# A change to a kernel

A Trainium2 kernel in raw Bass. Each change is traced through the code before it is run; then its result is given, and at the end why.

## The inputs

From the reference program:

~~~python
D_MODEL = 1024
BATCH = 1
SEQ = 2048
DEPTH = 2
CHUNK = 64
N_META = 16
Q_BLOCK = 128
N_MIXERS = 2
MLA_HEADS = 16
QK_NOPE = 64
QK_ROPE = 32
V_HEAD = 64
Q_LORA = 384
KV_LORA = 256
MLA_WIDTH = MLA_HEADS * V_HEAD
MLA_IN = Q_LORA + KV_LORA + QK_ROPE + MLA_WIDTH
ROPE_BASE = 10000.0
CONV_WIDTH = D_MODEL
CONV_K = 3
CONV_IN = 4 * CONV_WIDTH
DN_ALPHA = (2 * DEPTH) ** 0.25
DN_BETA = (8 * DEPTH) ** -0.25
N_MLA_LAYERS = (DEPTH + 1) // 2
N_CONV_LAYERS = DEPTH // 2
LN_EPS = 1e-5
RMS_EPS = 1e-6
NEG_INF = -1e30
kernel_name = 'chunked_mla_shortconv_deepnorm_trunk'
_drawn_inputs = setup_inputs
def setup_inputs(seed: int = 0) -> dict:
    key = jax.random.key(seed)
    ks = jax.random.split(key, 20)
    f32 = jnp.float32
    nrm = lambda k, shape, s: jax.random.normal(k, shape, f32) * s
    x = nrm(ks[0], (BATCH, SEQ, D_MODEL), 1.0)
    offset = jax.random.randint(ks[1], (BATCH, 1), 0, 8, dtype=jnp.int32) * CHUNK
    positions = (offset + jnp.arange(SEQ, dtype=jnp.int32)[None, :]).astype(jnp.int32)
    meta_tokens = nrm(ks[2], (N_META, D_MODEL), 1.0)
    ln_g = 1.0 + nrm(ks[3], (DEPTH, D_MODEL), 0.02)
    ln_b = nrm(ks[4], (DEPTH, D_MODEL), 0.02)
    mla_w_in = nrm(ks[5], (N_MLA_LAYERS, D_MODEL, MLA_IN), D_MODEL ** -0.5)
    mla_q_norm_g = 1.0 + nrm(ks[6], (N_MLA_LAYERS, Q_LORA), 0.02)
    mla_w_uq = nrm(ks[7], (N_MLA_LAYERS, Q_LORA, MLA_HEADS * (QK_NOPE + QK_ROPE)), Q_LORA ** -0.5)
    mla_kv_norm_g = 1.0 + nrm(ks[8], (N_MLA_LAYERS, KV_LORA), 0.02)
    mla_w_uk = nrm(ks[9], (N_MLA_LAYERS, KV_LORA, MLA_HEADS * QK_NOPE), KV_LORA ** -0.5)
    mla_w_uv = nrm(ks[10], (N_MLA_LAYERS, KV_LORA, MLA_HEADS * V_HEAD), KV_LORA ** -0.5 * DN_BETA)
    mla_w_o = nrm(ks[11], (N_MLA_LAYERS, MLA_WIDTH, D_MODEL), MLA_WIDTH ** -0.5 * DN_BETA)
    conv_w_in = nrm(ks[12], (N_CONV_LAYERS, D_MODEL, CONV_IN), D_MODEL ** -0.5)
    conv_w = nrm(ks[13], (N_CONV_LAYERS, CONV_K, CONV_WIDTH), CONV_K ** -0.5)
    conv_w_out = nrm(ks[14], (N_CONV_LAYERS, CONV_WIDTH, D_MODEL), CONV_WIDTH ** -0.5 * DN_BETA)
    return {'x': x, 'positions': positions, 'meta_tokens': meta_tokens,
            'ln_g': ln_g, 'ln_b': ln_b,
            'mla_w_in': mla_w_in, 'mla_q_norm_g': mla_q_norm_g, 'mla_w_uq': mla_w_uq,
            'mla_kv_norm_g': mla_kv_norm_g, 'mla_w_uk': mla_w_uk, 'mla_w_uv': mla_w_uv,
            'mla_w_o': mla_w_o,
            'conv_w_in': conv_w_in, 'conv_w': conv_w, 'conv_w_out': conv_w_out}
def setup_inputs(seed=0):
    import zlib
    import numpy as np
    out = dict(_drawn_inputs(seed))
    spreads = {}
    factors = {'meta_tokens': 8.0,
     'mla_w_in': 5.577,
     'mla_q_norm_g': 8.0,
     'mla_w_uq': 6.371,
     'mla_kv_norm_g': 8.0,
     'mla_w_uk': 6.791,
     'mla_w_uv': 5.574,
     'mla_w_o': 5.581}
    for name, (base, spread) in spreads.items():
        noise = np.random.default_rng([zlib.crc32(name.encode()), seed]).standard_normal(out[name].shape)
        drawn = base * np.exp(spread * noise) if base else spread * noise
        out[name] = __import__('jax').numpy.asarray(drawn.astype(out[name].dtype))
    for name, factor in factors.items():
        out[name] = (out[name] * factor).astype(out[name].dtype)
    return out
~~~

## The kernel

This version passes the check below. Parts that the changes do not touch are left out, as marked.

~~~python
import concourse.bass as bass
import numpy as np
from concourse import mybir
from collections import namedtuple
from contextlib import ExitStack
F32 = mybir.dt.float32
F32R = mybir.dt.float32r
I32 = mybir.dt.int32
ALU = mybir.AluOpType
ACT = mybir.ActivationFunctionType
AX = mybir.AxisListType.X
P = 128
D = 1024
KD = D // P
SEQ, META = 2048, 16
T = SEQ + META
PAD = P - META
TP = T + PAD
HEADS, NOPE, ROPE, VH = 16, 64, 32, 64
PAIRS = HEADS // 2
QL, KVL = 384, 256
KQ, KKV = QL // P, KVL // P
# ... lines 23 to 27 left out
HALF = 512
NT = SEQ // P
# ... lines 30 to 35 left out
def split_matmul(nc, out, w_hi, w_lo, x_hi, x_lo, start, stop):
    nc.tensor.matmul(out, w_hi, x_hi, start=start, stop=False)
    nc.tensor.matmul(out, w_hi, x_lo, start=False, stop=False)
    return nc.tensor.matmul(out, w_lo, x_hi, start=False, stop=stop)
# ... lines 40 to 43 left out
CA = 258
# ... lines 45 to 61 left out
OUTS = [(kind, g) + o for kind, g in STEPS_P if kind != "p" for o in outputs_of(kind, g)]
# ... lines 63 to 65 left out
STAGE = 8
def stage_slots():
    slot, stores, after, at = [], [0] * STAGE, [], 0
    last, queries_stored = [None] * STAGE, []
# ... lines 70 to 92 left out
    last, loads, free, value = [-1] * 4, [0] * 4, [], []
# ... lines 94 to 111 left out
def load_queries(sp, raw, h, queries, semaphore, parts=range(3)):
# ... lines 113 to 117 left out
def load_values(sp, raw_v, h, v_d, semaphore, parts=range(3)):
    cols = slice(h * VH, h * VH + VH)
# ... lines 120 to 126 left out
def stage_p(nc, own, dram):
    x_a, w_x, w_uk, w_uv, w_uq, pos, constants, ident_d, k_d, kr_d, v_d, queries, z_d, sines_d = dram
    wx_hi, wx_lo, region, rot, stage = own.big_hi, own.big_lo, own.region, own.rot, own.stage
    work, small, w_raw = own.work, own.small, own.w_raw
    stored = own.stored
    with ExitStack() as ctx:
        sb = lambda n, s, d=F32: ctx.enter_context(nc.sbuf_tensor(n, s, d))
        sem = lambda n: ctx.enter_context(nc.semaphore(n))
        x_raw = own.x_raw.rearrange("p (k t) -> p k t", t=CA)
        x_hi, x_lo = sb("p_x_hi", [P, 2, KD, CA], F32R), sb("p_x_lo", [P, 2, KD, CA], F32R)
        means, consts = own.means, own.consts
        g_sb, rc = consts[:, 0:KKV + KQ], consts[:, KKV + KQ:]
        banks = ctx.enter_context(nc.psum_tensor("p_banks", [P, 8, HALF], F32))
# ... lines 140 to 144 left out
        k_hi, k_lo, q_hi, q_lo = first_parts(own)
# ... lines 146 to 412 left out
        def _(pe):
# ... lines 414 to 444 left out
            def make(r):
# ... lines 446 to 466 left out
                else:
                    w = W_SLOT[6 + m]
                    for k in range(KD):
                        last = split_matmul(nc, bank, wx_hi[:, w, k * P:k * P + P], wx_lo[:, w, k * P:k * P + P],
# ... lines 471 to 494 left out
        def _(dve):
# ... lines 496 to 540 left out
            def normalise(g):
                n, first = tiles_of(g), 0 if g < NCA else KKV
                for j in range(n):
                    last = nc.vector.scalar_tensor_tensor(craw[:, j, :], craw[:, j, :], g_sb[:, first + j:first + j + 1], rt, ALU.mult, ALU.mult)
# ... lines 545 to 548 left out
            def take(r):
                dve.wait_ge(made, r + 1)
                stage_free(dve, r)
                if OUTS[r][2] == "r":
                    for table, to in ((0, stage_of(r)), (64, sines_of(r))):
                        for part in (0, 64):
                            last = nc.vector.tensor_tensor(to[part:part + 64], bank_of(r)[part:part + 64], rot[table:table + 64, chunk_cols(OUTS[r][1])], ALU.mult)
# ... lines 556 to 558 left out
            def split_half(g, n):
                dve.wait_ge(xh_done, 2 * g + n + 1)
                part = slice(4 * n, 4 * n + 4)
                ins = nc.vector.tensor_tensor(x_lo[:, g, part], x_raw[:, part, :], x_hi[:, g, part].bitcast(F32), ALU.subtract)
# ... lines 563 to 597 left out
            for kind, g in STEPS_P:
# ... lines 599 to 684 left out
                if chain:
                    latent(g + 1)
# ... lines 687 to 695 stand in the diff
    sizes = [T, 2 * KQ * CA, 6 * CA, 4 * HALF, KD * CA, STAGE * CA]
    arena = ground[:, 0:sum(sizes)]
    rot, work, small, w_raw, x_raw, stage = (arena[:, sum(sizes[:n]):sum(sizes[:n + 1])] for n in range(6))
    raw_v = work[:, 0:(NT + 1) * VH]
    o_b, o_t = (arena[:, at:at + 2 * P + META] for at in (T + (NT + 1) * VH, T + (NT + 1) * VH + 2 * P + META))
    p = arena[:, sum(sizes) - PSLOTS * HALF:].rearrange("p (a b) -> p a b", b=HALF)
# ... lines 702 to 709 stand in the diff
UNITS = len(UNIT_CHUNKS)
RING, MAXCH = 5, 5
# ... lines 712 to 742 left out
SCORES = [(h, u, j, x) for h in range(HEADS) for u in range(UNITS) for j in unit_tiles(u) for x in range(chunk_count(u, j))]
SCORE_AT = {s: n for n, s in enumerate(SCORES)}
PRODUCTS = [(h, u, x) for h in range(HEADS) for u in range(UNITS) for x in range(len(UNIT_CHUNKS[u]))]
TURNED = [(SCORE_AT[h, u, j, x], g) for g, (h, u, x) in enumerate(PRODUCTS) for j in unit_tiles(u) if x < chunk_count(u, j)]
# ... lines 747 to 750 left out
PER_HEAD = len(SCORES) // HEADS
# ... lines 752 to 754 left out
def steps(order):
# ... lines 756 to 758 left out
    last = [letter for letter, late in zip(order, lagging) if late]
    out = []
    for letter in first + list(order) * (HEADS - 1) + last:
# ... lines 762 to 766 left out
WO_PIECES = KD
SUMS_BEFORE = 5
# ... lines 769 to 775 stand in the diff
    k_hi, k_lo, q_hi, q_lo = first_parts(own)
    raw_w = own.work[:, 0:D]
    with ExitStack() as ctx:
        sb = lambda n, s, d=F32: ctx.enter_context(nc.sbuf_tensor(n, s, d))
        sem = lambda n: ctx.enter_context(nc.semaphore(n))
        v = sb("b_v", [P, 2, NT + 1, 2 * VH], F32R)
        pt_hi, pt_lo = sb("b_pt_hi", [P, 2, 8 * P], F32R), sb("b_pt_lo", [P, 2, 8 * P], F32R)
        sizes = [2 * MAXCH, 8, 2 * (NT + 1) * MAXCH, 2 * (NT + 1), 1]
# ... lines 784 to 792 stand in the diff
        keys_loaded = lambda h: 64 * (h - 1) + 16
        queries_loaded = lambda h: 64 * h
        k_split, q_split, v_split, wo_split = sem("b_k_split"), sem("b_q_split"), sem("b_v_split"), sem("b_wo_split")
        scores, m_done, exps = sem("b_scores"), sem("b_m_done"), sem("b_exps")
        t_done, pt_hi_done, pt_split, pv_done = sem("b_t_done"), sem("b_pt_hi_done"), sem("b_pt_split"), sem("b_pv_done")
# ... lines 798 to 808 stand in the diff
            w = unit_width(u)
            return pt[:, g % 2, 0:blocks * w].rearrange("p (c q) -> p c q", q=w)
        raw_gate = raw[:, :].rearrange("p (a t) -> p a t", t=GATE)
        gate_cols = lambda m: slice(m % 4 * GATE, m % 4 * GATE + GATE)
        @block.sync
        def _(sp):
            def next_keys(h):
                if h:
                    sp.wait_ge(q_split, h)
                if h >= 3:
                    sp.wait_ge(gate_out, 16 * (2 * h - 4))
                sp.dma_start(raw[0:64, :], k_d[(h + 1) // 2, 64 * ((h + 1) % 2):64 * ((h + 1) % 2) + 64, :]).then_inc(raw_in, 16)
            def next_queries(h, parts):
                sp.wait_ge(k_split, h + 1)
                load_queries(sp, raw, h + 1, queries, raw_in, parts)
            def next_values(h, parts):
# ... lines 825 to 831 left out
            def next_weights(h):
                sp.wait_ge(v_split, h + 1)
                sp.dma_start(raw_w, w_o[h]).then_inc(raw_v_in, 16)
            def output(n):
                h, u = n // UNITS, n % UNITS
                sp.wait_ge(o_done, n + 1)
                rows = o_d[h // 2, 64 * (h % 2):64 * (h % 2) + 64, :]
                t0 = META + 2 * P * u
                sp.dma_start(rows[:, t0:t0 + 2 * P], o_t[half(n), 0:2 * P]).then_inc(o_out[n % 2], 16)
                if u == 0:
                    sp.dma_start(rows[:, 0:META], o_t[half(n), 2 * P:]).then_inc(o_out[n % 2], 16)
            def sums(h):
                sp.wait_ge(r_done, h + 1)
                sp.dma_start(r_d[h:h + 1, META:T].rearrange("a (j p) -> p (a j)", p=P), r_sb[:, h % 2, 0:NT], allow_slow_non_contiguous=True).then_inc(r_out, 16)
                sp.dma_start(r_d[h:h + 1, 0:META].rearrange("a p -> p a"), r_sb[0:META, h % 2, NT:], allow_slow_non_contiguous=True).then_inc(r_out, 16)
            def last_sums():
                sp.wait_ge(r_copied, 1)
                sp.dma_start(r_d[HEADS - 1:HEADS, META:T].rearrange("a (j p) -> (a j) p", p=P), r_t[0:NT, :]).then_inc(r_out, 16)
# ... lines 850 to 856 stand in the diff
                sp.dma_start(own.meta[:, META_LAST], o_d[KD - 1, :, 0:META]).then_inc(own.meta_in, 16)
            def meta_sums():
                sp.wait_ge(r_out, 32 * HEADS)
                for e in range(2):
                    sp.dma_start(own.meta[64 * e:64 * e + 64, META_SUMS], r_d[HEADS - 2 + e:HEADS - 1 + e, 0:META].to_broadcast([64, META])).then_inc(own.meta_in, 16)
            def ungated(m):
                pair = m // 4
                if m == 0:
                    for s in range(STAGE):
                        sp.wait_ge(stored[s], STORED[s])
                if m % 4 == 0:
                    sp.wait_ge(r_out, 32 * (2 * pair + 2))
                    sp.wait_ge(o_out[0], 16 * same_parity((2 * pair + 2) * UNITS - 2))
                    sp.wait_ge(o_out[1], 16 * same_parity((2 * pair + 2) * UNITS - 1))
                if m:
                    sp.wait_ge(gate_out, 16 * m)
# ... lines 873 to 967 left out
        def _(act):
            act.wait_ge(sums_set, 4)
            for letter, n in SCALAR_STEPS:
                if letter == "E":
                    if n == RING:
                        nc.scalar.activation(v[:, 0, 1:, 0:VH], raw_v_blocks[:, 1:], ACT.Copy).then_inc(first_hi, 1)
                        nc.scalar.activation(v[0:META, 0, 0, 0:VH], raw_v_blocks[0:META, 0], ACT.Copy).then_inc(first_hi, 1)
                    h, u, j, x = SCORES[n]
# ... lines 976 to 979 left out
                    if n == FIRST_STAGED:
                        for s in range(STAGE):
                            act.wait_ge(stored[s], STORED[s])
                    if n >= PSLOTS:
                        act.wait_ge(t_done, TURNED_AT[n - PSLOTS] + 1)
                    nc.scalar.activation(p[0:rows, n % PSLOTS, 0:w], banks[0:rows, n % RING, 0:w], ACT.Exp,
                                         bias=nmax[0:rows, tile % 8:tile % 8 + 1],
                                         accum_out=csum[0:rows, h % 2, j, x:x + 1]).then_inc(exps, 1)
                elif letter == "H":
# ... lines 989 to 994 stand in the diff
                    act.wait_ge(t_done, n + 1)
                    if g >= 2:
                        act.wait_ge(pv_done, g - 1)
                    nc.scalar.activation(turned(pt_hi, g, u, nb)[:, :, tile_columns(u, j)], tb[:, n % 2, 0:nb, 0:rows], ACT.Copy).then_inc(pt_hi_done, 1)
                else:
                    w = unit_width(n)
                    act.wait_ge(pv_done, UNIT_ENDS[n] + 1)
# ... lines 1002 to 1007 stand in the diff
                    if n and n % PER_HEAD == 0:
                        pe.wait_ge(q_split, h)
                    if n >= RING:
                        pe.wait_ge(exps, n - RING + 1)
# ... lines 1012 to 1014 left out
                    split_matmul(nc, banks[0:rows, n % RING, 0:w], q_hi[:, h % 2, t0:t0 + rows], q_lo[:, h % 2, t0:t0 + rows],
                                 k_hi[:, h % 2, k0:k0 + w], k_lo[:, h % 2, k0:k0 + w], True, True).then_inc(scores, 1)
                elif letter == "T":
                    if n == LAST_SUMS_AT:
                        pe.wait_ge(r_done, HEADS)
                        nc.tensor.transpose(banks[0:NT + 1, 0, 0:P], r_sb[:, (HEADS - 1) % 2, :], ident[:, :]).then_inc(r_turned, 1)
                    if n == 0:
                        pe.wait_ge(tb_set, 1)
                    s, _ = TURNED[n]
                    _, u, j, x = SCORES[s]
                    rows = tile_tokens(j)[1]
                    pe.wait_ge(exps, s + 1)
# ... lines 1027 to 1029 left out
                    for c, (_, keys, _) in enumerate(tile_blocks(u, j, x)):
                        last = nc.tensor.transpose(tb[0:keys, n % 2, c, 0:rows], p[0:rows, s % PSLOTS, col:col + keys], ident[0:rows, 0:rows])
# ... lines 1032 to 1037 stand in the diff
                            pe.wait_ge(first_split, 2)
                        else:
# ... lines 1040 to 1043 left out
                    part_of = lambda c: slice(P if n in UNIT_ENDS and c == len(blocks) - 1 else 0,
                                              2 * P + META if blocks[c][1] == META and u == 0 else 2 * P)
                    pe.wait_ge(pt_hi_done, LAST_TURNED[n] + 1)
                    for c, (k0, keys, vb) in enumerate(blocks):
                        nc.tensor.matmul(ob[:, part_of(c)], v[:, h % 2, vb, :], turned(pt_hi, n, u, len(blocks))[:, c, part_of(c)],
                                         start=(x == 0 and c == 0), stop=False)
                    pe.wait_ge(pt_split, LAST_TURNED[n] + 1)
                    for c, (k0, keys, vb) in enumerate(blocks):
# ... lines 1052 to 1057 stand in the diff
            def then(ins):
# ... lines 1059 to 1064 stand in the diff
                    dve.wait_ge(r_out, 32 * (h - 1))
                nc.vector.reduce_sum(r_sb[:, h % 2, 0:NT], csum[:, h % 2, 0:NT, :], axis=AX)
                then(nc.vector.reduce_sum(r_sb[:, h % 2, NT:], csum[:, h % 2, NT:, 0:1], axis=AX))
                nc.vector.reciprocal(r_sb[:, h % 2, :], r_sb[:, h % 2, :]).then_inc(r_done, 1)
            for letter, n in VECTOR_STEPS:
                if letter == "M":
                    if n == RING:
                        nc.vector.memset(tb[:, :, :, :], 0.0).then_inc(tb_set, 1)
                    if n == RING + 3:
                        dve.wait_ge(first_hi, 2)
                        nc.vector.tensor_tensor(v[:, 0, 1:, VH:], raw_v_blocks[:, 1:], v[:, 0, 1:, 0:VH].bitcast(F32), ALU.subtract).then_inc(first_split, 1)
                        nc.vector.tensor_tensor(v[0:META, 0, 0, VH:], raw_v_blocks[0:META, 0], v[0:META, 0, 0, 0:VH].bitcast(F32), ALU.subtract).then_inc(first_split, 1)
                    h, u, j, x = SCORES[n]
                    if n % PER_HEAD == RING + 3 and h:
                        inverse_sums(h - 1)
                    rows, w, chunks = tile_tokens(j)[1], sum(b[1] for b in tile_blocks(u, j, x)), chunk_count(u, j)
                    tile, bank = TILE_NUMBER[h, u, j], banks[:, n % RING]
                    dve.wait_ge(scores, n + 1)
# ... lines 1083 to 1085 left out
                    ins = nc.vector.tensor_reduce(top, bank[0:rows, 0:w], AX, ALU.max, negate=(chunks == 1))
                    if chunks == 1:
                        ins.then_inc(m_done, 1)
                    elif x == chunks - 1:
                        then(ins)
# ... lines 1091 to 1096 stand in the diff
                    _, u, j, x = SCORES[s]
                    nb, rows = len(tile_blocks(u, j, x)), tile_tokens(j)[1]
                    hi, lo = (turned(pt, g, u, nb)[:, :, tile_columns(u, j)] for pt in (pt_hi, pt_lo))
                    dve.wait_ge(pt_hi_done, n + 1)
                    nc.vector.tensor_tensor(lo, tb[:, n % 2, 0:nb, 0:rows], hi.bitcast(F32), ALU.subtract).then_inc(pt_split, 1)
                else:
                    w = unit_width(n)
                    dve.wait_ge(o_copied, n + 1)
                    if n >= 2:
                        dve.wait_ge(o_out[n % 2], 16 * same_parity(n - 2))
                    nc.vector.tensor_tensor(o_t[half(n), 0:w], ob[0:64, 0:w], o_b[half(n), 0:w], ALU.add).then_inc(o_done, 1)
NTC = TP // P
def half_stats(nc, y, stats, half):
    nc.vector.bn_stats(stats[:, 6 * half:6 * half + 6], y[:, half * HALF:half * HALF + HALF])
# ... lines 1111 to 1124 left out
LAG_C = 1
LAST_C = NTC - 1
WD = 344
# ... lines 1128 to 1133 left out
KH = KD // 2
# ... lines 1135 to 1166 left out
SPLIT_BEHIND = {5: range(0, 3), 6: range(3, 4), 2: range(4, 7), 7: range(7, 10), 4: range(10, 12), 3: range(12, 16)}
def add_matmul(nc, out, w_hi, w_lo, x_hi, x_lo, start, stop):
# ... lines 1169 to 1175 stand in the diff
        sb = lambda n, s, d=F32: ctx.enter_context(nc.sbuf_tensor(n, s, d))
        sem = lambda n: ctx.enter_context(nc.semaphore(n))
# ... lines 1178 to 1180 left out
        small, tiles = sb("c_small", [P, 9 * P]), sb("c_tiles", [P, 6 * D])
        ht_all, gb_all, stats = sb("c_ht", [P, 2 * KD * P]), sb("c_ln", [P, 2 * D]), sb("c_stats", [P, 2, 24])
        cu, taps = sb("d_cu", [P, 2 * WD]), sb("d_taps", [P, 3 * KD])
        gt_hi, gt_lo = (part(gt, n * 2 * KD * P, 2 * KD * P).rearrange("p (a k t) -> p a k t", a=2, t=P) for n in range(2))
        g_in = g_tiles[:, :].bitcast(F32).rearrange("p (a k t) -> p a k t", a=3, t=P)
        last_in, z_in, r_in = (part(small, n * 3 * P, 3 * P).rearrange("p (a t) -> p a t", t=P) for n in range(3))
        rows, y = ([part(tiles, (2 * i + n) * D, D) for i in range(3)] for n in range(2))
        ht, gb_ln = ht_all[:, :].rearrange("p (a k t) -> p a k t", a=2, t=P), gb_all[:, :].rearrange("p (a c) -> p a c", c=D)
        h_raw = part(ground, 0, KD * 2 * WD).rearrange("p (k t) -> p k t", t=2 * WD)
        h_sum = part(ground, KD * 2 * WD, 3 * KH * WD).rearrange("p (s k t) -> p s k t", s=3, t=WD)
        as_pair = lambda a: a.rearrange("p (g k c) -> p g k c", g=2, k=2)
        w_raw = [as_pair(part(ground, KD * 2 * WD + 3 * KH * WD, 4 * KH * P)), as_pair(part(tiles, 0, 2 * D))]
        w_sum = [a.rearrange("p (s c) -> p s c", s=4) for a in (part(tiles, 4 * D, 2 * D), gb_all[:, :])]
        u = part(small, 0, 3 * WD).rearrange("p (a t) -> p a t", t=WD)
        gate_b, s = part(tiles, 2 * D, 2 * WD), part(tiles, 2 * D + 2 * WD, 2 * WD)
        y_d = part(ht_all, 0, 2 * DSTEP).rearrange("p (a t) -> p a t", t=DSTEP)
        w_places = {m: (big, 2 * n * KH * P) for n, m in enumerate(FIRST_USE[:6])}
        w_places[FIRST_USE[6]] = (gt, 2 * KH * WD)
        w_hi, w_lo = ({m: part(a, at + n * KH * P, KH * P) for m, (a, at) in w_places.items()} for n in range(2))
# ... lines 1200 to 1206 stand in the diff
        e_y, e_rows, e_gb = (a.rearrange("p (a c) -> p a c", c=D) for a in (part(tiles, 0, 2 * D), part(tiles, 4 * D, 2 * D), gb_all[:, :]))
        e_stats = stats[:, 0]
        e_ps = lambda par, half: banks[:, (6, 2)[par] + half]
        y_ps = lambda i, half: banks[:, 2 * (i % 2) + half]
        h_ps = lambda i, half: banks[:, 4 + 2 * (i % 2 if i < LAST_C else 1) + half]
        BANK = {m: n for m, n in zip((1, 6, 7, 4, 2, 5, 3), ((2, 5), (2, 5), (2, 5), (2, 5), (4, 1), (3, 0), (3, 0)))}
        bank = lambda n, m: banks[:, BANK[m][n % 2], 0:WD]
# ... lines 1214 to 1216 left out
        weighted, gated, gt_hi_done, gt_split = sem("c_weighted"), sem("c_gated"), sem("c_gt_hi_done"), sem("c_gt_split")
        wo_done, last_done, y_done, th_done, ht_done = sem("c_wo_done"), sem("c_last_done"), sem("c_y_done"), sem("c_th_done"), sem("c_ht_done")
# ... lines 1219 to 1233 left out
        gated_raw = lambda i: g_in[:, i % 3, 0:KD - 1] if i else meta[:, 0:KD - 1]
        last_raw = lambda i: last_in[:, i % 3] if i else meta[:, META_LAST]
# ... lines 1236 to 1260 left out
        def _(sp):
# ... lines 1262 to 1396 left out
            for half in range(2):
                cols = slice(half * HALF, half * HALF + HALF)
                sp.wait_ge(e_last_affined, half + 1)
                sp.dma_start(out[SEQ - P:SEQ, cols], e_y[:, 1, cols]).then_inc(e_rows_out[1], 16)
# ... lines 1401 to 1403 left out
        def _(act):
            def gate_hi(i):
                n = tokens(i)[1]
# ... lines 1407 to 1415 stand in the diff
                nc.scalar.activation(stats[0:n, i % 2, 16:17], stats[0:n, i % 2, 14:15], ACT.Abs_reciprocal_sqrt).then_inc(rooted, 1)
            def turn(i):
                n = tokens(i)[1]
                if i >= 2:
                    act.wait_ge(ht_out[i % 2], 16 * (i // 2))
                for half in range(2):
                    act.wait_ge(th_done, 2 * i + half + 1)
                    nc.scalar.activation(ht[:, i % 2, 4 * half:4 * half + 4, 0:n],
                                         h_ps(i, half).rearrange("p (k t) -> p k t", t=P)[:, :, 0:n], ACT.Copy).then_inc(ht_done, 1)
                act.wait_ge(ht_done, 2 * i + 2)
                act.dma_start(h_t_d[:, :, at_row(i):at_row(i) + n].rearrange("k p t -> p k t"), ht[:, i % 2, :, 0:n]).then_inc(ht_out[i % 2], 16)
# ... lines 1427 to 1539 left out
                    later_hi(i, par)
            later_root(NTE // 2 - 1, 0)
# ... lines 1542 to 1547 stand in the diff
                for half in range(2):
                    if i >= 2:
                        pe.wait_ge(y_done, 2 * (i - 2) + half + 1)
                    cols = slice(half * HALF, half * HALF + HALF)
                    for k in range(KD):
                        last = split_matmul(nc, y_ps(i, half)[0:n], gt_hi[:, i % 2, k, 0:n], gt_lo[:, i % 2, k, 0:n],
                                            wo_hi[:, k, cols], wo_lo[:, k, cols], k == 0, k == KD - 1)
                    last.then_inc(wo_done, 1)
            def project_last(i):
                pe.wait_ge(gt_split, 2 * i + 2)
                pe.wait_ge(y_done, 2 * (i - 2) + 2)
                for k in range(KD):
                    for half in range(2):
                        cols = slice(half * HALF, half * HALF + HALF)
                        last = split_matmul(nc, y_ps(i, half), gt_hi[:, i % 2, k], gt_lo[:, i % 2, k],
                                            wo_hi[:, k, cols], wo_lo[:, k, cols], k == 0, k == KD - 1)
                    last.then_inc(last_done, 1)
                    if k == KD - 2:
                        turn(i - LAG_C)
            def turn(i):
                n = tokens(i)[1]
                pe.wait_ge(affined, i + 1)
                before = i - 2 if i < LAST_C else i - 1
                for half in range(2):
                    if i >= 2:
                        pe.wait_ge(ht_done, 2 * before + half + 1)
                    for b in range(4):
                        k = half * 4 + b
                        last = nc.tensor.transpose(h_ps(i, half)[:, b * P:b * P + n], y[i % 3][0:n, k * P:k * P + P], ident[0:n, 0:n])
# ... lines 1577 to 1586 stand in the diff
                pe.wait_ge(w_split, W_AT[n, m])
                if n % PER_PASS == 0:
                    pe.wait_ge(h_split, 7 * p + FIRST_USE.index(m) + 1)
                if n < 2 and m in (1, 2, 5):
                    at = BANK[m][n]
                    if at < 4:
                        pe.wait_ge(y_done, 2 * (LAST_C if at < 2 else LAST_C - 1) + 2)
                    else:
                        pe.wait_ge(ht_done, 2 * (LAST_C - 2) + 2)
# ... lines 1596 to 1605 left out
                for k in range(KH):
                    cols = slice(k * P, k * P + P)
                    last = add_matmul(nc, bank(n, m), w_hi[m][:, cols], w_lo[m][:, cols], h_hi[m][:, k], h_lo[m][:, k],
# ... lines 1609 to 1615 left out
            with pe.Fori(0, NTE // 2) as i:
                for par in range(2):
                    t = i * 2 + par
                    pe.wait_ge(e_gt_split, t + 3)
                    for half in range(2):
                        pe.wait_ge(e_y_done, t * 2 + (half + 1))
                        for k in range(KD):
                            piece = half * KD + k
                            pe.wait_ge(e_w_split, piece + 1)
                            last = split_matmul(nc, e_ps(par, half), e_gt_hi[:, par, k * P:k * P + P], e_gt_lo[:, par, k * P:k * P + P],
                                                e_hi[piece], e_lo[piece], k == 0, k == KD - 1)
                        last.then_inc(e_wo_done, 1)
        @block.vector
        def _(dve):
            steps = [0]
            def then(ins):
                steps[0] += 1
                ins.then_inc(dve_step, 1)
                dve.wait_ge(dve_step, steps[0])
            def gate(i):
                n = tokens(i)[1]
                dve.wait_ge(*raw_loaded(i))
                nc.vector.tensor_tensor(z_raw(i)[:, 0:n], z_raw(i)[:, 0:n], r_raw(i)[:, 0:n], ALU.mult).then_inc(weighted, 1)
                dve.wait_ge(weighted, i + 1)
# ... lines 1640 to 1649 stand in the diff
                if i >= 3:
                    dve.wait_ge(rows_out[i % 3], 16 * (i // 3))
                    dve.wait_ge(th_done, 2 * (i - 3) + 2)
                for half in range(2):
                    cols = slice(half * HALF, half * HALF + HALF)
                    if i < LAST_C:
                        dve.wait_ge(wo_done, 2 * i + half + 1)
                    else:
                        dve.wait_ge(last_done, KD)
                    nc.vector.scalar_tensor_tensor(y[i % 3][0:n, cols], rows[i % 3][0:n, cols], ALPHA, y_ps(i, half)[0:n], ALU.mult, ALU.add).then_inc(y_done, 1)
# ... lines 1660 to 1746 left out
            def later_norm(i, par, last=False):
# ... lines 1748 to 1755 left out
                for half in range(2):
                    cols = slice(half * HALF, half * HALF + HALF)
# ... lines 1758 to 1763 left out
                if last:
                    for half in range(2):
                        cols = slice(half * HALF, half * HALF + HALF)
# ... lines 1767 to 1847 left out
def lay_out(x, positions, meta_tokens, ln_g, ln_b, mla_w_in, mla_q_norm_g, mla_w_uq, mla_kv_norm_g,
            mla_w_uk, mla_w_uv, mla_w_o, conv_w_in, conv_w, conv_w_out):
    f32 = np.float32
    own = np.ascontiguousarray
# ... lines 1852 to 1857 left out
    half = np.power(f32(10000.0), -np.arange(0, ROPE, 2, dtype=f32) / f32(ROPE))
# ... lines 1859 to 1868 left out
    return {
# ... lines 1870 to 1877 left out
        "w_o": own(mla_w_o[0].reshape(KD, P, D)),
# ... lines 1879 to 1883 left out
def program(nc, ins, out):
    scratch = lambda n, s: nc.dram_tensor(n, s, F32, kind="Internal").ap()
    k_d, kr_d, v_d, z_d = scratch("keys", [PAIRS, P, T]), scratch("rope_keys", [ROPE, T]), scratch("values", [T, D]), scratch("gates", [KD, P, T])
    queries = scratch("queries", [PAIRS, P, T]), scratch("cos_queries", [HEADS // 4, P, T]), scratch("sin_queries", [HEADS // 4, P, T])
    o_d, r_d, og_d = scratch("o_t", [KD, P, T]), scratch("inverse_sums", [HEADS, T]), scratch("o_gated", [KD, P, T])
    s_d = scratch("weight_sums", [PER_PASS, P, 4 * KH * P])
    sines_d = scratch("sines", [2, P, QUARTER])
# ... lines 1891 to 1905 stand in the diff
    from concourse.bass_utils import run_bass_kernel_spmd
    nc = bacc.Bacc("TRN2", target_bir_lowering=False, num_devices=1)
    arrays = lay_out(**{n: np.asarray(a) for n, a in inputs.items()})
    ins = {n: nc.dram_tensor(n, a.shape, mybir.dt.from_np(a.dtype), kind="ExternalInput").ap() for n, a in arrays.items()}
    out = nc.dram_tensor("out", (SEQ, D), F32, kind="ExternalOutput").ap()
    program(nc, ins, out)
    result = run_bass_kernel_spmd(nc, [arrays], core_ids=[0])
    return result.results[0]["out"].reshape(1, SEQ, D)
~~~

## The check

Each version is built for the chip and then run in the instruction-level simulator with its race detector on. The run must end, and the outputs must be finite and agree with the reference within bounds. A version can fail by a data race, a semaphore race, a deadlock, NaN or inf, wrong values, a read of memory that it has not written, or a refusal by the build. The simulator fills memory that was never written with NaN and refuses most reads of bytes that still belong to an earlier tile.

## Change 1, to the kernel above

~~~diff
--- before.py
+++ after.py
@@ -687,9 +687,9 @@
                 for r in mine[first + 4:]:
                     take(r)
 PSLOTS = 14
-Own = namedtuple("Own", "region big_hi big_lo rot work small w_raw x_raw stage means consts small_b raw_v o_b o_t p ident stored o_out r_out gate_out meta meta_in")
+Own = namedtuple("Own", "region big_hi big_lo rot work small w_raw x_raw stage means consts small_b raw_v o_b o_t p ident stored o_out r_out gate_out meta meta_in meta_first")
 GROUND_P = 2 * P + KKV + KQ + 3
-def own_memory(nc, ctx, outer, ident, ground, big_hi, big_lo):
+def own_memory(nc, ctx, outer, ident, meta_first, ground, big_hi, big_lo):
     sb = lambda n, s, d=F32: ctx.enter_context(nc.sbuf_tensor(n, s, d))
     sem = lambda n: outer.enter_context(nc.semaphore(n))
     region = sb("region", [P, 8 * T], F32R)
@@ -702,8 +702,10 @@
     means, consts = (ground[:, sum(sizes) + at:sum(sizes) + to] for at, to in ((0, 2 * P), (2 * P, GROUND_P)))
     return Own(region, big_hi, big_lo, rot, work, small, w_raw, x_raw, stage, means.rearrange("p (a c) -> p a c", c=P), consts, ground[:, sum(sizes):], raw_v, o_b, o_t, p, ident,
                [sem(f"stored{i}") for i in range(STAGE)],
-               [sem(f"o_out{i}") for i in range(2)], sem("r_out"), sem("gate_out"), work[:, 2 * P:2 * P + (KD + 3) * META].rearrange("p (a t) -> p a t", t=META), sem("meta_in"))
-META_LAST, META_GATE, META_SUMS, META_IN = KD - 1, KD, KD + 1, 80
+               [sem(f"o_out{i}") for i in range(2)], sem("r_out"), sem("gate_out"), work[:, 2 * P:2 * P + (KD + 3) * META].rearrange("p (a t) -> p a t", t=META), sem("meta_in"), meta_first)
+META_LAST, META_GATE, META_SUMS, META_IN = KD - 1, KD, KD + 1, 64
+META_READY, META_PARTS = 6, KD - 1
+META_EARLY = 4
 def first_parts(own):
     return [own.region[:, 2 * n * T:2 * n * T + 2 * T].rearrange("p (a t) -> p a t", t=T) for n in range(4)]
 UNIT_CHUNKS = [(2,), (2, 2), (3, 3), (2, 3, 3), (3, 3, 4), (3, 3, 3, 3), (3, 3, 4, 4), (3, 3, 3, 3, 4)]
@@ -769,7 +771,7 @@
 LAST_SUMS_AT = len(TURNED) - 2
 GATE = T // 4
 FIRST_STAGED = (PSLOTS * HALF - STAGE * CA) // HALF
-def stage_b(nc, own, dram):
+def stage_b(nc, own, psum, dram):
     k_d, v_d, queries, z_d, w_o, o_d, r_d, g_d = dram
     ident, wo_hi, wo_lo, raw, raw_v, p, o_b, o_t = own.ident, own.big_hi, own.big_lo, own.rot, own.raw_v, own.p, own.o_b, own.o_t
     stored = own.stored
@@ -784,9 +786,8 @@
         cmax, nmax, csum, r_sb, zero = (own.small_b[:, sum(sizes[:i]):sum(sizes[:i + 1])] for i in range(5))
         cmax, r_sb = (a.rearrange("p (a b) -> p a b", a=2) for a in (cmax, r_sb))
         csum = csum.rearrange("p (a b c) -> p a b c", a=2, c=MAXCH)
-        banks = ctx.enter_context(nc.psum_tensor("b_ring", [P, RING, HALF], F32))
-        tb = ctx.enter_context(nc.psum_tensor("b_transposed", [P, 2, 4, P], F32))
-        ob = ctx.enter_context(nc.psum_tensor("b_o_ps", [P, HALF], F32))
+        banks, ob = psum[:, 0:RING], psum[:, RING + 2]
+        tb = psum[:, RING:RING + 2].rearrange("p a (c q) -> p a c q", q=P)
         raw_in, raw_v_in = sem("b_raw_in"), sem("b_raw_v_in")
         zero_set, tb_set = sem("b_zero_set"), sem("b_tb_set")
         first_hi, first_split, hi_done = sem("b_first_hi"), sem("b_first_split"), sem("b_hi_done")
@@ -798,11 +799,14 @@
         o_copied, o_done, o_out = sem("b_o_copied"), sem("b_o_done"), own.o_out
         r_done, r_out, dve_step = sem("b_r_done"), own.r_out, sem("b_dve_step")
         r_turned, r_copied = sem("b_r_turned"), sem("b_r_copied")
+        meta_gated_in, meta_hi_done, meta_split = sem("b_meta_gated_in"), sem("b_meta_hi_done"), sem("b_meta_split")
         r_t = own.work[0:NT + 1, 0:P]
         gate_in, weighted, gated, sums_set = (sem("b_" + n) for n in ("gate_in", "weighted", "gated", "sums_set"))
         gate_out = own.gate_out
         block = ctx.enter_context(nc.Block())
         raw_v_blocks = raw_v.rearrange("p (b d) -> p b d", d=VH)
+        meta_parts = [a[:, 0, 0:(META_PARTS - 1) * META].rearrange("p (k t) -> p k t", t=META) for a in (k_hi, k_lo)]
+        meta_first = [own.meta_first[:, n * META:n * META + META] for n in range(2)]
         half = lambda n: slice(64 * (n % 2), 64 * (n % 2) + 64)
         unit_width = lambda n: 2 * P + META if n % UNITS == 0 else 2 * P
         def turned(pt, g, u, blocks):
@@ -850,7 +854,7 @@
                 sp.dma_start(r_d[HEADS - 1:HEADS, 0:META], r_t[NT:NT + 1, 0:META]).then_inc(r_out, 16)
             def meta_tile():
                 sp.wait_ge(gate_out, 16 * (2 * HEADS - 4))
-                sp.dma_start(own.meta[:, 0:KD - 1], g_d[0:KD - 1, :, 0:META].rearrange("k p t -> p k t")).then_inc(own.meta_in, 16)
+                sp.dma_start(own.meta[:, 0:KD - 1], g_d[0:KD - 1, :, 0:META].rearrange("k p t -> p k t")).then_inc(meta_gated_in, 16)
                 sp.dma_start(own.meta[:, META_GATE], z_d[KD - 1, :, 0:META]).then_inc(own.meta_in, 16)
                 for n in range(2):
                     sp.wait_ge(o_out[0], 16 * same_parity((HEADS - 1 - n) * UNITS))
@@ -989,6 +993,11 @@
                     if n == LAST_SUMS_AT:
                         act.wait_ge(r_turned, 1)
                         nc.scalar.activation(r_t, banks[0:NT + 1, 0, 0:P], ACT.Copy).then_inc(r_copied, 1)
+                    if n == len(TURNED) - META_READY:
+                        act.wait_ge(meta_gated_in, 16)
+                        act.wait_ge(scores, PER_HEAD * (HEADS - 1))
+                        nc.scalar.activation(meta_parts[0], own.meta[:, 1:META_PARTS], ACT.Copy).then_inc(meta_hi_done, 1)
+                        nc.scalar.activation(meta_first[0], own.meta[:, 0], ACT.Copy).then_inc(meta_hi_done, 1)
                     s, g = TURNED[n]
                     _, u, j, x = SCORES[s]
                     nb, rows = len(tile_blocks(u, j, x)), tile_tokens(j)[1]
@@ -1002,6 +1011,11 @@
                     nc.scalar.activation(o_b[half(n), 0:w], ob[64:P, 0:w], ACT.Copy).then_inc(o_copied, 1)
         @block.tensor
         def _(pe):
+            def meta_products(half, parts):
+                cols = slice(half * HALF, half * HALF + HALF)
+                for k in parts:
+                    hi, lo = (meta_first if k == 0 else [a[:, k - 1] for a in meta_parts])
+                    split_matmul(nc, banks[0:META, half], hi, lo, wo_hi[:, k, cols], wo_lo[:, k, cols], k == half, False)
             for letter, n in TENSOR_STEPS:
                 if letter == "S":
                     h, u, j, x = SCORES[n]
@@ -1032,6 +1046,13 @@
                         col += keys
                     last.then_inc(t_done, 1)
                 else:
+                    if n == len(PRODUCTS) - 1:
+                        pe.wait_ge(meta_split, 2)
+                        pe.wait_ge(wo_split, WO_PIECES)
+                        pe.wait_ge(exps, len(SCORES))
+                        pe.wait_ge(r_copied, 1)
+                        meta_products(0, range(META_PARTS))
+                        meta_products(1, range(1, META_EARLY))
                     h, u, x = PRODUCTS[n]
                     if n % PRODUCTS_PER_HEAD == 0:
                         if h == 0:
@@ -1052,6 +1073,7 @@
                         last = nc.tensor.matmul(ob[:, part_of(c)], v[:, h % 2, vb, :], turned(pt_lo, n, u, len(blocks))[:, c, part_of(c)],
                                                 start=False, stop=(n in UNIT_ENDS and c == len(blocks) - 1))
                     last.then_inc(pv_done, 1)
+            meta_products(1, range(META_EARLY, META_PARTS))
         @block.vector
         def _(dve):
             steps = [0]
@@ -1059,6 +1081,10 @@
                 steps[0] += 1
                 ins.then_inc(dve_step, 1)
                 dve.wait_ge(dve_step, steps[0])
+            def split_meta():
+                dve.wait_ge(meta_hi_done, 2)
+                nc.vector.tensor_tensor(meta_parts[1], own.meta[:, 1:META_PARTS], meta_parts[0].bitcast(F32), ALU.subtract).then_inc(meta_split, 1)
+                nc.vector.tensor_tensor(meta_first[1], own.meta[:, 0], meta_first[0].bitcast(F32), ALU.subtract).then_inc(meta_split, 1)
             def inverse_sums(h):
                 dve.wait_ge(exps, PER_HEAD * (h + 1))
                 if h >= 2:
@@ -1091,6 +1117,8 @@
                         nc.vector.tensor_reduce(nmax[0:rows, tile % 8:tile % 8 + 1], cmax[0:rows, tile % 2, 0:chunks], AX, ALU.max,
                                                 negate=True).then_inc(m_done, 1)
                 elif letter == "L":
+                    if n == len(TURNED) - META_READY + 2:
+                        split_meta()
                     if n == len(TURNED) - SUMS_BEFORE:
                         inverse_sums(HEADS - 1)
                     s, g = TURNED[n]
@@ -1169,7 +1197,7 @@
     nc.tensor.matmul(out, w_hi, x_hi, start=start, stop=False, skip_group_check=True)
     nc.tensor.matmul(out, w_hi, x_lo, start=False, stop=False, skip_group_check=True)
     return nc.tensor.matmul(out, w_lo, x_hi, start=False, stop=stop, skip_group_check=True)
-def stage_cde(nc, ident, ground, big, o_out, r_out, gate_out, meta, meta_in, dram):
+def stage_cde(nc, ident, ground, big, o_out, r_out, gate_out, meta, meta_in, meta_first, banks, dram):
     x_rows, og_d, o_d, z_d, r_d, ln, h_d, h_t_d, w_conv, taps_d, s_d, g_d, w_out, ln_e, out = dram
     wo_hi, wo_lo = (big[:, n * KD * D:(n + 1) * KD * D].rearrange("p (k c) -> p k c", c=D) for n in range(2))
     with ExitStack() as ctx:
@@ -1200,7 +1228,6 @@
         places = {1: (rows_first, 0), 5: (rows_first, 2 * KH * WD), 4: (gt, 0), 6: (g_tiles, 0)}
         places.update({m: (big, at) for m, (at, done) in BIG_ROWS.items()})
         h_hi, h_lo = ({m: part(a, at + n * KH * WD, KH * WD).rearrange("p (k t) -> p k t", t=WD) for m, (a, at) in places.items()} for n in range(2))
-        banks = ctx.enter_context(nc.psum_tensor("cd_banks", [P, 8, HALF], F32))
         later_w, later_gt = part(ground, 0, KD * D).rearrange("p (k c) -> p k c", c=D), [part(ground, KD * D, D), part(ground, KD * D + 2 * D, D)]
         e_hi, e_lo = ([part(big, at, HALF) for at in LATER_PLACES[n::2]] for n in range(2))
         e_gt_hi, e_gt_lo = (part(rows_first, n * 2 * D, 2 * D).rearrange("p (a t) -> p a t", t=D) for n in range(2))
@@ -1407,9 +1434,10 @@
                 act.wait_ge(*raw_loaded(i))
                 if i >= 2:
                     act.wait_ge(wo_done, 2 * (i - 2) + 2)
-                nc.scalar.activation(gt_hi[:, i % 2, 0:KD - 1, 0:n], gated_raw(i)[:, :, 0:n], ACT.Copy).then_inc(gt_hi_done, 1)
+                if i:
+                    nc.scalar.activation(gt_hi[:, i % 2, 0:KD - 1, 0:n], gated_raw(i)[:, :, 0:n], ACT.Copy).then_inc(gt_hi_done, 1)
                 act.wait_ge(gated, i + 1)
-                nc.scalar.activation(gt_hi[:, i % 2, KD - 1, 0:n], last_raw(i)[:, 0:n], ACT.Copy).then_inc(gt_hi_done, 1)
+                nc.scalar.activation(gt_hi[:, i % 2, KD - 1, 0:n], last_raw(i)[:, 0:n], ACT.Copy).then_inc(gt_hi_done, 1 if i else 2)
             def root(i):
                 n = tokens(i)[1]
                 act.wait_ge(var_done, i + 1)
@@ -1542,6 +1570,17 @@
             later_root(NTE // 2 - 1, 1)
         @block.tensor
         def _(pe):
+            def finish_meta():
+                for half in range(2):
+                    cols = slice(half * HALF, half * HALF + HALF)
+                    if half:
+                        split_matmul(nc, y_ps(0, half)[0:META], meta_first[:, 0:META], meta_first[:, META:], wo_hi[:, 0, cols], wo_lo[:, 0, cols], False, False)
+                for half in range(2):
+                    cols = slice(half * HALF, half * HALF + HALF)
+                    pe.wait_ge(gt_split, 2)
+                    last = split_matmul(nc, y_ps(0, half)[0:META], gt_hi[:, 0, KD - 1, 0:META], gt_lo[:, 0, KD - 1, 0:META],
+                                        wo_hi[:, KD - 1, cols], wo_lo[:, KD - 1, cols], False, True)
+                    last.then_inc(wo_done, 1)
             def project(i):
                 n = tokens(i)[1]
                 pe.wait_ge(gt_split, 2 * i + 2)
@@ -1577,10 +1616,10 @@
                     last.then_inc(th_done, 1)
             for free, n in ((e_gt_split, 2), (e_wo_done, 4), (e_y_done, 4)):
                 pe.sem_inc(free, n)
-            for i in range(LAST_C):
+            finish_meta()
+            for i in range(1, LAST_C):
                 project(i)
-                if i >= LAG_C:
-                    turn(i - LAG_C)
+                turn(i - LAG_C)
             project_last(LAST_C)
             for n, m in DORDER:
                 p = n // PER_PASS
@@ -1640,10 +1679,11 @@
                 nc.vector.tensor_tensor(last_raw(i)[:, 0:n], last_raw(i)[:, 0:n], z_raw(i)[:, 0:n], ALU.mult).then_inc(gated, 1)
             def gate_lo(i):
                 n = tokens(i)[1]
-                dve.wait_ge(gt_hi_done, 2 * i + 1)
-                nc.vector.tensor_tensor(gt_lo[:, i % 2, 0:KD - 1, 0:n], gated_raw(i)[:, :, 0:n], gt_hi[:, i % 2, 0:KD - 1, 0:n].bitcast(F32), ALU.subtract).then_inc(gt_split, 1)
+                if i:
+                    dve.wait_ge(gt_hi_done, 2 * i + 1)
+                    nc.vector.tensor_tensor(gt_lo[:, i % 2, 0:KD - 1, 0:n], gated_raw(i)[:, :, 0:n], gt_hi[:, i % 2, 0:KD - 1, 0:n].bitcast(F32), ALU.subtract).then_inc(gt_split, 1)
                 dve.wait_ge(gt_hi_done, 2 * i + 2)
-                nc.vector.tensor_tensor(gt_lo[:, i % 2, KD - 1, 0:n], last_raw(i)[:, 0:n], gt_hi[:, i % 2, KD - 1, 0:n].bitcast(F32), ALU.subtract).then_inc(gt_split, 1)
+                nc.vector.tensor_tensor(gt_lo[:, i % 2, KD - 1, 0:n], last_raw(i)[:, 0:n], gt_hi[:, i % 2, KD - 1, 0:n].bitcast(F32), ALU.subtract).then_inc(gt_split, 1 if i else 2)
             def residual(i):
                 n, st = tokens(i)[1], stats[:, i % 2]
                 dve.wait_ge(rows_in[i % 3], 16 * (i // 3 + 1))
@@ -1891,15 +1931,17 @@
     h_d, h_t_d, g_d = scratch("h_rows", [TP, D]), scratch("h_t", [KD, P, TP]), scratch("g_t", [KD, P, SEQ])
     with ExitStack() as ctx:
         ident = ctx.enter_context(nc.sbuf_tensor("identity", [P, P], F32))
+        meta_first = ctx.enter_context(nc.sbuf_tensor("meta_first", [P, 2 * META], F32R))
         ground = ctx.enter_context(nc.sbuf_tensor("ground", [P, GROUND], F32))
         with ExitStack() as early:
             big = early.enter_context(nc.sbuf_tensor("big", [P, 2 * KD * D], F32R))
             big_hi, big_lo = (big[:, n * KD * D:(n + 1) * KD * D].rearrange("p (k c) -> p k c", c=D) for n in range(2))
             with ExitStack() as inner:
-                own = own_memory(nc, inner, ctx, ident, ground, big_hi, big_lo)
+                own = own_memory(nc, inner, ctx, ident, meta_first, ground, big_hi, big_lo)
                 stage_p(nc, own, [ins[n] for n in ("x_a", "w_x", "w_uk", "w_uv", "w_uq", "pos", "constants", "ident")] + [k_d, kr_d, v_d, queries, z_d, sines_d])
-                stage_b(nc, own, [k_d, v_d, queries, z_d, ins["w_o"], o_d, r_d, og_d])
-            stage_cde(nc, ident, ground, big, own.o_out, own.r_out, own.gate_out, own.meta, own.meta_in,
+                banks = ctx.enter_context(nc.psum_tensor("banks", [P, 8, HALF], F32))
+                stage_b(nc, own, banks, [k_d, v_d, queries, z_d, ins["w_o"], o_d, r_d, og_d])
+            stage_cde(nc, ident, ground, big, own.o_out, own.r_out, own.gate_out, own.meta, own.meta_in, own.meta_first, banks,
                      [ins["x_rows"], og_d, o_d, z_d, r_d, ins["ln"][0], h_d, h_t_d, ins["w_conv"], ins["taps"], s_d, g_d, ins["w_out"], ins["ln"][1], out])
 def kernel(**inputs):
     import concourse.bacc as bacc
~~~

### Trace

1. The hunks, in order.
- `Own` gains `meta_first`. `META_IN` goes from 80 to 64. New constants: `META_READY` 6, `META_PARTS` 7, `META_EARLY` 4.
- `stage_b` slices a shared PSUM tensor: `banks` 0-4, `tb` 5-6, `ob` 7.
- New semaphores `meta_gated_in`, `meta_hi_done`, `meta_split`. `meta_parts` lies in slot 0 of `k_hi`/`k_lo`.
- The gated meta DMA now increments `meta_gated_in`.
- ACT writes the high parts in H at `len(TURNED) - 6`.
- PE gets `meta_products` before the last product and after the loop.
- DVE gets `split_meta` in L at `len(TURNED) - 4`.
- `stage_cde` drops its own `cd_banks`. Tile 0 skips parts 0 to 6 in `gate_hi`/`gate_lo`, and `finish_meta` replaces `project(0)`.
- `program` allocates `meta_first` (32 words) and `banks` in the outer context.

2. PSUM space and shapes. The old layout was 5 + 2 + 1 banks, and the new one is one tensor of 8. `nc.psum_tensor("banks", ...)` comes after `stage_p` has returned and its `ExitStack` has closed `p_banks`. `tb` is `[P, 2, 512]` rearranged with q=128 to `[P, 2, 4, 128]`, the old shape. `ob` is `[P, 512]`. No 16-bank moment exists.

3. SBUF space is near the limit, so bytes are added.
- `region` is 8·2064·4 = 66048, `big` 65536, `identity` 512.
- `ground`: the arena is 2064+1548+1548+2048+2064+2064 = 11336 words plus `GROUND_P` 264 = 11600. Stage cde needs 5504+4128+2048 = 11680 words, or 46720 bytes. `GROUND` itself is in a hidden line.
- `stage_b` adds `v` 2·17·128·4 = 17408 and `pt` 16384.
- Sum: 66048+65536+512+46720+33792 = 212608, and 212736 with `meta_first`'s 128. Per the Trainium skill's page on SBUF, about 208 KiB is usable, which leaves at most a few hundred bytes.
- `stage_p` adds 33024 in the printed tensors, less than 33792.
- Stage cde: `small` 4608, `tiles` 24576, `c_ht` and `c_ln` 16384, `stats` 192, `cu` 2752, `taps` 96. From their views, `gt` is 16384, `g_tiles` 12288 and `rows_first` 22016. With identity, ground and big that is 212064, then 212192. All fit on the printed numbers.

4. Are the `k_hi`/`k_lo` slot 0 bytes free? Keys of head h use slot `h % 2`. `act.wait_ge(scores, PER_HEAD * (HEADS - 1))` means heads 0 to 14 are fully multiplied, so slot 0's last reader, head 14, is done. Head 15 reads slot 1. `meta_parts` is `a[:, 0, 0:96]` viewed `[P, 6, 16]`, and `own.meta[:, 1:7]` has the same shape. DVE's `k_lo` write follows `meta_hi_done` 2, behind the same wait.

5. Could ACT deadlock on `meta_gated_in`? In `meta_tile` the DMA's own wait is only `gate_out` at 16·28, pairs 0 to 6. The later wait in `meta_tile` is on unit 120's output. The last unit has chunks of 3,3,3,3,4 and two tiles, so `len-6` is deep inside unit 127. If SP ran `last_sums()` first, it would wait for `r_copied`, which ACT posts at `len-2`, and a cycle would arise. The call order is left out. The separate `meta_sums`, which waits `r_out` 32·HEADS, suggests that `meta_tile` stands before the last sums, but this stays unseen. No printed line shows a cycle.

6. Other waits. DVE: `split_meta` at `len-4` needs ACT's H at `len-6`, and `inverse_sums(15)` at `len-5` precedes it, needing all exps. PE before the last product waits `meta_split` 2, `wo_split` 8, all exps and `r_copied` 1. `r_copied` comes from ACT at H `len-2`, which needs PE's T at `len-2` and its `r_turned`. The last product needs `pt_hi_done` for the last turned tile anyway, so PE's T steps are already issued. H's `pv_done >= g-1` asks only for products before the last. No circle results.

7. Banks 0 and 1 under the new matmuls. Their earlier users are scores (exps complete, each after the DVE maximum through `m_done`) and the transposed sums in bank 0 (`r_copied`). Afterwards ACT and DVE touch only bank 7 and `tb`. Bank collision closes.

8. Accumulation flags. Half 0: k=0 starts (`k == half`), then 1 to 6. Half 1: k=1 starts, 2 and 3, then 4 to 6 after the loop. `finish_meta` adds k=0 to half 1 and k=7 to both. Each half gets 0 to 7 once. Only one start hits each bank, and the interleaved product group is in bank 7; the Trainium skill's PSUM page says that a first matmul clears just its own bank's bits. `y_ps(0, half)` is `banks[:, half]`, the same banks, and the tensor lives on in the outer context.

9. `meta_first` lifetime. It is written by ACT (high, columns 0:16) and DVE (low, 16:32), and `meta_split` 2 covers both. It is read as `meta_first[:, 0:META]` and `[:, META:]` in cde, outside `inner`. The parts in `region` are read only inside `stage_b`.

10. Trailing `meta_products(1, range(4, 7))` carries no increment, and stage cde reuses `region`. Does anything order the reads? They are PE's last work in the `nc.Block()`, and only the block's end separates the stages. The printed lines do not show the barrier, but the whole stage change already depends on it. For bank 1, PE's matmuls complete in program order, and `finish_meta`'s `wo_done` comes later on PE.

11. Counts. `meta_in`: z 16, last rows 16, sums 32, total 64, equal to the new `META_IN`. Tile 0: `gt_hi_done` rises by 2 at once and DVE waits 2; `gt_split` rises by 2 and `finish_meta` waits 2. Tile 1 then waits 3 and 4 as before. `wo_done` gets one per half, so `residual(0)` is served with 1 and 2. `turn(0)` follows `project(1)`, the old order.

12. Operands: ACT and DVE write SBUF float32r, and PE reads float32r pairs with 16 stationary and 512 moving columns. `own.meta` at words 256 to 432 of `work` avoids `r_t` at 0 to 128. Legal and disjoint.

13. Weighing. The riskiest new access is the write into `k_hi` slot 0 during head 15, closed by the `scores` wait. The remaining doubts are the hidden place of `meta_tile` in SP's order, the small SBUF margin and the block's end. None of these yields a fault from the printed lines, so the forecast is a pass.

Verdict before the run: it passes the check (chance of passing: 77 in 100).

### Result

The version passed the check.

## Why change 1 passed

A near version read memory that it had not written, or went out of bounds:

~~~text
RuntimeError: Attempt to read data for psum tensor cd_banks (id: 5) accessed memory that's potentially conflicting with
  - b_ring (line 789, 
~~~

From that version to this one:

~~~diff
--- before.py
+++ after.py
@@ -772,5 +772,5 @@
 GATE = T // 4
 FIRST_STAGED = (PSLOTS * HALF - STAGE * CA) // HALF
-def stage_b(nc, own, dram):
+def stage_b(nc, own, psum, dram):
     k_d, v_d, queries, z_d, w_o, o_d, r_d, g_d = dram
     ident, wo_hi, wo_lo, raw, raw_v, p, o_b, o_t = own.ident, own.big_hi, own.big_lo, own.rot, own.raw_v, own.p, own.o_b, own.o_t
@@ -787,7 +787,6 @@
         cmax, r_sb = (a.rearrange("p (a b) -> p a b", a=2) for a in (cmax, r_sb))
         csum = csum.rearrange("p (a b c) -> p a b c", a=2, c=MAXCH)
-        banks = ctx.enter_context(nc.psum_tensor("b_ring", [P, RING, HALF], F32))
-        tb = ctx.enter_context(nc.psum_tensor("b_transposed", [P, 2, 4, P], F32))
-        ob = ctx.enter_context(nc.psum_tensor("b_o_ps", [P, HALF], F32))
+        banks, ob = psum[:, 0:RING], psum[:, RING + 2]
+        tb = psum[:, RING:RING + 2].rearrange("p a (c q) -> p a c q", q=P)
         raw_in, raw_v_in = sem("b_raw_in"), sem("b_raw_v_in")
         zero_set, tb_set = sem("b_zero_set"), sem("b_tb_set")
@@ -1199,5 +1198,5 @@
     nc.tensor.matmul(out, w_hi, x_lo, start=False, stop=False, skip_group_check=True)
     return nc.tensor.matmul(out, w_lo, x_hi, start=False, stop=stop, skip_group_check=True)
-def stage_cde(nc, ident, ground, big, o_out, r_out, gate_out, meta, meta_in, meta_first, dram):
+def stage_cde(nc, ident, ground, big, o_out, r_out, gate_out, meta, meta_in, meta_first, banks, dram):
     x_rows, og_d, o_d, z_d, r_d, ln, h_d, h_t_d, w_conv, taps_d, s_d, g_d, w_out, ln_e, out = dram
     wo_hi, wo_lo = (big[:, n * KD * D:(n + 1) * KD * D].rearrange("p (k c) -> p k c", c=D) for n in range(2))
@@ -1230,5 +1229,4 @@
         places.update({m: (big, at) for m, (at, done) in BIG_ROWS.items()})
         h_hi, h_lo = ({m: part(a, at + n * KH * WD, KH * WD).rearrange("p (k t) -> p k t", t=WD) for m, (a, at) in places.items()} for n in range(2))
-        banks = ctx.enter_context(nc.psum_tensor("cd_banks", [P, 8, HALF], F32))
         later_w, later_gt = part(ground, 0, KD * D).rearrange("p (k c) -> p k c", c=D), [part(ground, KD * D, D), part(ground, KD * D + 2 * D, D)]
         e_hi, e_lo = ([part(big, at, HALF) for at in LATER_PLACES[n::2]] for n in range(2))
@@ -1942,6 +1940,7 @@
                 own = own_memory(nc, inner, ctx, ident, meta_first, ground, big_hi, big_lo)
                 stage_p(nc, own, [ins[n] for n in ("x_a", "w_x", "w_uk", "w_uv", "w_uq", "pos", "constants", "ident")] + [k_d, kr_d, v_d, queries, z_d, sines_d])
-                stage_b(nc, own, [k_d, v_d, queries, z_d, ins["w_o"], o_d, r_d, og_d])
-            stage_cde(nc, ident, ground, big, own.o_out, own.r_out, own.gate_out, own.meta, own.meta_in, own.meta_first,
+                banks = ctx.enter_context(nc.psum_tensor("banks", [P, 8, HALF], F32))
+                stage_b(nc, own, banks, [k_d, v_d, queries, z_d, ins["w_o"], o_d, r_d, og_d])
+            stage_cde(nc, ident, ground, big, own.o_out, own.r_out, own.gate_out, own.meta, own.meta_in, own.meta_first, banks,
                      [ins["x_rows"], og_d, o_d, z_d, r_d, ins["ln"][0], h_d, h_t_d, ins["w_conv"], ins["taps"], s_d, g_d, ins["w_out"], ins["ln"][1], out])
 def kernel(**inputs):
~~~

The easiest place to break was the hand-over of half-finished sums. `meta_products` leaves parts 0 to 6 of half 0 and parts 1 to 6 of half 1 in banks 0 and 1 during `stage_b`. `finish_meta` then adds to `y_ps(0, half)` in `stage_cde` with start `False`, so it depends on what those banks already hold.

The line that keeps this right is `banks = ctx.enter_context(nc.psum_tensor("banks", [P, 8, HALF], F32))`. It is entered in the outer context and passed to both stages. `psum[:, 0:RING]` in `stage_b` and `banks[:, 2 * (i % 2) + half]` at tile 0 then name the same banks of one live tensor.

The near version allocated `b_ring` in `stage_b` and `cd_banks` in `stage_cde`. Its message says a read of `cd_banks` met memory potentially conflicting with `b_ring`. The reader is likely a `finish_meta` matmul that accumulates, since it comes first; the message does not name the instruction. The deciding rule is the checker's, from the message and the stated check: it refuses most reads, under a later tensor, of bytes that still belong to an earlier one. The PSUM page ties accumulation bits to physical banks, so the near version's values would likely survive on a chip (not run).

The trace in hindsight. The forecast was right. Step 8 decided it: it counts parts 0 to 7 once per half and notes that `y_ps(0, half)` is "the same banks, and the tensor lives on in the outer context". Step 13 names the `k_hi` write as riskiest instead. Step 5 guessed SP's call order, step 7 used the left-out `m_done` wait of ACT, and step 10 used an unprinted block end. The result settles, for the simulator, that no deadlock arises from that order, that the SBUF allocations build (the small margin of step 3 rests on a `GROUND` that is not printed), and that the trailing `meta_products` reads raise no race.

To carry over. When a change leaves a partial PSUM sum in one stage for a matmul in the next, check that both stages address it through one tensor whose allocation spans both, not merely through the same bank numbers.
